# Gated block mixing trailing-mean pooling and causal convolution, with squared-ReLU MLP

A Trainium2 kernel in Tile, and a series of changes to it. Each change is traced through the code, then its result is given.

The kernel walks the 2048-token sequence in four blocks of 512 tokens, with features on the 128 partitions. Every weight tile of a `product` is loaded by DMA and split into a `hi` and a `lo` part, and `product` accumulates hi·hi, hi·lo and lo·hi matmuls in one PSUM bank per output tile. The depthwise convolution is the generator `conv_steps`, whose steps `bg` interleaves with the matmul phases of the mixer and the MLP. Norms take their sums of squares through matmuls, and `inv_rms` forms the inverse root on the Vector engine and broadcasts it through `rb`. Tile derives all semaphores from the reads and writes, and tiles of one tag share the slots of their pool in code order.

## The reference

~~~python
import jax, jax.numpy as jnp
from jax import lax
import numpy as np
D_MODEL = 1024
BATCH = 1
SEQ = 2048
DEPTH = 1
CHUNK = 64
POOL_WIDTH = D_MODEL // 2
POOL_GROUPS = 4
POOL_GROUP_DIM = POOL_WIDTH // POOL_GROUPS
POOL_WINDOWS = (2, 4, 8, 16)
CONV_WIDTH = D_MODEL // 2
CONV_K = 31
D_FF = 4 * D_MODEL
IN_COLS = POOL_WIDTH + 2 * CONV_WIDTH + 2 * D_MODEL
EPS = 1e-6
kernel_name = "hybrid_pool_conformer_conv_gated_block"
def rmsnorm(x, g):
    xf = x.astype(jnp.float32)
    y = xf * lax.rsqrt(jnp.mean(xf * xf, axis=-1, keepdims=True) + EPS)
    return (y * g.astype(jnp.float32)).astype(x.dtype)
def layernorm(x, g, b):
    xf = x.astype(jnp.float32)
    mu = jnp.mean(xf, axis=-1, keepdims=True)
    var = jnp.mean(jnp.square(xf - mu), axis=-1, keepdims=True)
    y = (xf - mu) * lax.rsqrt(var + EPS)
    return (y * g.astype(jnp.float32) + b.astype(jnp.float32)).astype(x.dtype)
def trailing_mean_minus_self(u, window):
    uf = u.astype(jnp.float32)
    c = jnp.cumsum(uf, axis=1)
    c_prev = jnp.pad(c, ((0, 0), (window, 0), (0, 0)))[:, : u.shape[1], :]
    count = jnp.minimum(jnp.arange(1, u.shape[1] + 1, dtype=jnp.float32), float(window))
    mean = (c - c_prev) / count[None, :, None]
    return (mean - uf).astype(u.dtype)
def pool_mixer(u, pool_w, pool_scale, w_pool_out):
    groups = jnp.split(u, POOL_GROUPS, axis=-1)
    pooled = jnp.stack([trailing_mean_minus_self(g, w) for g, w in zip(groups, POOL_WINDOWS)], axis=2)
    mixed = jnp.einsum('bsgc,gcd->bsgd', pooled, pool_w)
    mixed = mixed.reshape(u.shape) * pool_scale
    return mixed @ w_pool_out
def conformer_conv(glu_in, conv_w, conv_b, ln_g, ln_b, w_conv_out):
    a, gate = jnp.split(glu_in, 2, axis=-1)
    v = a * jax.nn.sigmoid(gate)
    rhs = conv_w.astype(v.dtype)[:, None, :]
    v = lax.conv_general_dilated(v, rhs, window_strides=(1,), padding=[(CONV_K - 1, 0)],
                                 dimension_numbers=('NWC', 'WIO', 'NWC'),
                                 feature_group_count=CONV_WIDTH) + conv_b
    v = layernorm(v, ln_g, ln_b)
    v = jax.nn.silu(v)
    return v @ w_conv_out
def setup_inputs(seed: int = 0) -> dict:
    key = jax.random.key(seed)
    ks = jax.random.split(key, 20)
    L, D = DEPTH, D_MODEL
    nrm = lambda k, shape, fan_in: jax.random.normal(k, shape, jnp.float32) * (fan_in ** -0.5)
    gain = lambda k, shape: 1.0 + 0.05 * jax.random.normal(k, shape, jnp.float32)
    return {
        "x": jax.random.normal(ks[0], (BATCH, SEQ, D), jnp.float32),
        "norm_mix_pre": gain(ks[1], (L, D)),
        "w_in": nrm(ks[2], (L, D, IN_COLS), D),
        "pool_w": nrm(ks[3], (L, POOL_GROUPS, POOL_GROUP_DIM, POOL_GROUP_DIM), POOL_GROUP_DIM),
        "pool_scale": gain(ks[4], (L, POOL_WIDTH)),
        "w_pool_out": nrm(ks[5], (L, POOL_WIDTH, D), POOL_WIDTH),
        "conv_w": nrm(ks[6], (L, CONV_K, CONV_WIDTH), CONV_K),
        "conv_b": 0.02 * jax.random.normal(ks[7], (L, CONV_WIDTH), jnp.float32),
        "conv_ln_g": gain(ks[8], (L, CONV_WIDTH)),
        "conv_ln_b": 0.02 * jax.random.normal(ks[9], (L, CONV_WIDTH), jnp.float32),
        "w_conv_out": nrm(ks[10], (L, CONV_WIDTH, D), CONV_WIDTH),
        "w_o": nrm(ks[11], (L, D, D), D),
        "norm_mix_post": gain(ks[12], (L, D)),
        "norm_mlp_pre": gain(ks[13], (L, D)),
        "w_up": nrm(ks[14], (L, D, D_FF), D),
        "w_down": nrm(ks[15], (L, D_FF, D), D_FF),
        "norm_mlp_post": gain(ks[16], (L, D)),
    }
def reference(x, norm_mix_pre, w_in, pool_w, pool_scale, w_pool_out, conv_w, conv_b,
              conv_ln_g, conv_ln_b, w_conv_out, w_o, norm_mix_post, norm_mlp_pre,
              w_up, w_down, norm_mlp_post):
    for l in range(DEPTH):
        h = rmsnorm(x, norm_mix_pre[l])
        proj = h @ w_in[l]
        u_pool, u_glu, g_a, g_b = jnp.split(
            proj, [POOL_WIDTH, POOL_WIDTH + 2 * CONV_WIDTH, POOL_WIDTH + 2 * CONV_WIDTH + D_MODEL], axis=-1)
        branch_a = pool_mixer(u_pool, pool_w[l], pool_scale[l], w_pool_out[l])
        branch_b = conformer_conv(u_glu, conv_w[l], conv_b[l], conv_ln_g[l], conv_ln_b[l], w_conv_out[l])
        merged = jax.nn.sigmoid(g_a) * branch_a + jax.nn.sigmoid(g_b) * branch_b
        x = x + rmsnorm(merged @ w_o[l], norm_mix_post[l])
        h = rmsnorm(x, norm_mlp_pre[l])
        f = jnp.square(jax.nn.relu(h @ w_up[l])) @ w_down[l]
        x = x + rmsnorm(f, norm_mlp_post[l])
    return x
_drawn_inputs = setup_inputs
def setup_inputs(seed=0):
    import zlib
    import numpy as np
    out = dict(_drawn_inputs(seed))
    spreads = {}
    factors = {'conv_b': 3.583, 'conv_ln_b': 6.818}
    for name, (base, spread) in spreads.items():
        noise = np.random.default_rng([zlib.crc32(name.encode()), seed]).standard_normal(out[name].shape)
        drawn = base * np.exp(spread * noise) if base else spread * noise
        out[name] = __import__('jax').numpy.asarray(drawn.astype(out[name].dtype))
    for name, factor in factors.items():
        out[name] = (out[name] * factor).astype(out[name].dtype)
    return out
~~~

## The kernel

This version passes the check below.

~~~python
from contextlib import ExitStack
import concourse.bass as bass
import concourse.tile as tile
from concourse import mybir
from concourse._compat import with_exitstack
from concourse.masks import make_identity
F32 = mybir.dt.float32
F32R = mybir.dt.float32r
I32 = mybir.dt.int32
AF = mybir.ActivationFunctionType
ALU = mybir.AluOpType
NOSYNC = mybir.DependencyInfo(mybir.DependencyClass.NoSync, mybir.DependencyReason.SCHED_ONLY)
P = 128
D = 1024
SEQ = 2048
T = 512
NB = SEQ // T
DC = D // P
CW = 512
CC = CW // P
TAPS = 31
DFF = 4096
WINDOWS = (2, 4, 8, 16)
HALO = 16
EPS = 1e-6
MAGIC = float(0x5F3759DF)
C_PRE = 0
C_PSC = 8
C_CB = 12
C_LG = 16
C_LB = 20
C_POST = 24
C_MPRE = 32
C_MPOST = 40
C_CNT = 48
C_CW = C_CNT + 4 * HALO
NCONST = C_CW + CC * TAPS
def f32(ap):
    return ap.bitcast(F32)
@with_exitstack
def block_kernel(
    ctx: ExitStack,
    tc: tile.TileContext,
    xt: bass.AP,
    w_in: bass.AP,
    w_pool: bass.AP,
    w_po: bass.AP,
    w_co: bass.AP,
    w_o: bass.AP,
    w_up: bass.AP,
    w_down: bass.AP,
    params: bass.AP,
    out: bass.AP,
):
    nc = tc.nc
    def pool(name, bufs, **kw):
        return ctx.enter_context(tc.tile_pool(name=name, bufs=bufs, **kw))
    PS = dict(space=bass.MemoryType.PSUM)
    p_const = pool("const", 1)
    p_a = pool("pa", 16)
    p_b = pool("pb", 16)
    p_x = pool("px", 16)
    p_acc = pool("pacc", 8)
    p_yz = pool("pyz", 9)
    p_tr = pool("ptr", 6)
    p_u = pool("pu", 2)
    p_s = pool("psc", 2)
    p_ss = pool("pss", 2)
    p_r = pool("prr", 2)
    p_dg = pool("pdg", 1)
    p_sm = pool("psm", 4)
    p_wr = pool("pwr", 2)
    p_wh = pool("pwh", 3)
    p_wl = pool("pwl", 3)
    ps_mm = pool("psmm", 5, **PS)
    ps_st = pool("psst", 1, **PS)
    ps_rb = pool("psrb", 2, **PS)
    seq = [0]
    def nm(s):
        seq[0] += 1
        return f"{s}_{seq[0]}"
    def mk(pl, tag, dt=F32, shape=(P, T)):
        return pl.tile(list(shape), dt, tag=tag, name=nm(tag))
    cst = p_const.tile([P, NCONST], F32, tag="cst", name="cst")
    nc.sync.dma_start(cst, params)
    ident = p_const.tile([P, P], F32, tag="ident", name="ident")
    make_identity(nc, ident)
    ones = p_const.tile([P, P], F32, tag="ones", name="ones")
    nc.gpsimd.memset(ones, 1.0)
    inv_d = p_const.tile([P, 1], F32, tag="invd", name="inv_d")
    nc.gpsimd.memset(inv_d, 1.0 / D)
    inv_c = p_const.tile([P, 1], F32, tag="invc", name="inv_c")
    nc.gpsimd.memset(inv_c, 1.0 / CW)
    mean_c = p_const.tile([P, P], F32, tag="meanc", name="mean_c")
    nc.gpsimd.memset(mean_c, 1.0 / CW)
    v = [p_const.tile([P, TAPS - 1 + T], F32, tag=f"v{c}", name=f"v{c}") for c in range(CC)]
    uh = [p_const.tile([P, HALO], F32, tag=f"uh{c}", name=f"uh{c}") for c in range(CC)]
    for c in range(CC):
        nc.gpsimd.memset(v[c][:, : TAPS - 1], 0.0)
        nc.gpsimd.memset(uh[c], 0.0)
    def col(i):
        return cst[:, i : i + 1]
    def load_w(src, n=D):
        raw = mk(p_wr, "wr", F32, (P, D))
        hi = mk(p_wh, "wh", F32R, (P, D))
        lo = mk(p_wl, "wl", F32R, (P, D))
        nc.sync.dma_start(raw[:, :n], src)
        nc.scalar.copy(hi[:, :n], raw[:, :n])
        nc.vector.tensor_tensor(lo[:, :n], raw[:, :n], f32(hi[:, :n]), op=ALU.subtract)
        return hi, lo
    def product(w, at, rhs):
        hi, lo = w
        ps = mk(ps_mm, "mm")
        n = len(rhs)
        for k, (xh, xl) in enumerate(rhs):
            wk = hi[:, (at + k) * P : (at + k + 1) * P]
            nc.tensor.matmul(ps, wk, xh, start=(k == 0), stop=False)
            nc.tensor.matmul(ps, wk, xl, start=False, stop=False)
        for k, (xh, _) in enumerate(rhs):
            wk = lo[:, (at + k) * P : (at + k + 1) * P]
            nc.tensor.matmul(ps, wk, xh, start=False, stop=(k == n - 1))
        return ps
    def split(src, pl, tag):
        hi = mk(pl, tag, F32R)
        lo = mk(pl, tag, F32R)
        nc.scalar.copy(hi, src)
        i = nc.vector.tensor_tensor(lo, src, f32(hi), op=ALU.subtract)
        return (hi, lo), i
    def add_square(ss, src, first):
        if first:
            nc.scalar.activation(ss, src, AF.Square)
        else:
            sq = mk(p_tr, "tr")
            nc.scalar.activation(sq, src, AF.Square)
            nc.vector.tensor_tensor(ss, ss, sq, op=ALU.add)
    def inv_rms(ss, inv_n):
        G = T // P
        st = mk(ps_st, "st", F32, (P, G))
        for g in range(G):
            nc.tensor.matmul(
                st[:, g : g + 1], ss[:, g * P : (g + 1) * P], inv_n, start=True, stop=True
            )
        a = mk(p_sm, "sa", F32, (P, G))
        nc.vector.tensor_scalar(a, st, EPS, None, op0=ALU.add)
        h = mk(p_sm, "sh", I32, (P, G))
        nc.vector.tensor_scalar(h, a.bitcast(I32), 1, None, op0=ALU.logical_shift_right)
        y = mk(p_sm, "sy", I32, (P, G))
        nc.vector.tensor_scalar(y, h, -1.0, MAGIC, op0=ALU.mult, op1=ALU.add)
        y = f32(y)
        for _ in range(3):
            t = mk(p_sm, "s1", F32, (P, G))
            nc.vector.tensor_tensor(t, y, y, op=ALU.mult)
            t2 = mk(p_sm, "s2", F32, (P, G))
            nc.vector.scalar_tensor_tensor(t2, t, -0.5, a, op0=ALU.mult, op1=ALU.mult)
            y2 = mk(p_sm, "sy", F32, (P, G))
            nc.vector.scalar_tensor_tensor(y2, t2, 1.5, y, op0=ALU.add, op1=ALU.mult)
            y = y2
        dg = mk(p_dg, "dg", F32)
        nc.vector.tensor_tensor(
            dg.rearrange("p (g q) -> p g q", g=G),
            ident.unsqueeze(1).to_broadcast([P, G, P]),
            y.unsqueeze(2).to_broadcast([P, G, P]),
            op=ALU.mult,
        )
        rb = mk(ps_rb, "rb")
        nc.tensor.matmul(rb, ones, dg, start=True, stop=True)
        return rb
    def load_x(b):
        x = []
        for c in range(DC):
            t = mk(p_x, "x")
            nc.sync.dma_start(t, xt[b, :, c * T : (c + 1) * T])
            x.append(t)
        return x
    def norm_in(x):
        ss = mk(p_ss, "ss")
        for c in range(DC):
            add_square(ss, x[c], c == 0)
        rb = inv_rms(ss, inv_d)
        r = mk(p_r, "r")
        nc.scalar.copy(r, rb)
        return r
    def normed(x, r, gain, pl, tag, after=None):
        h = []
        for c in range(DC):
            t = mk(p_tr, "tr")
            i = nc.vector.scalar_tensor_tensor(t, x[c], col(gain + c), r, op0=ALU.mult, op1=ALU.mult)
            if after is not None:
                tc.add_manual_dep(i.ins, after, NOSYNC, reason="slots")
            hc, _ = split(t, pl, tag)
            h.append(hc)
        return h
    def glu(h, first):
        for c in range(CC):
            if not first:
                nc.vector.tensor_copy(v[c][:, : TAPS - 1], v[c][:, T:])
            w = load_w(w_in[12 - CC + c])
            pg = product(w, 0, h)
            sg = mk(p_tr, "tr")
            nc.scalar.activation(sg, pg, AF.Sigmoid)
            w = load_w(w_in[4 + c])
            pa = product(w, 0, h)
            nc.vector.tensor_tensor(v[c][:, TAPS - 1 :], pa, sg, op=ALU.mult)
    def conv_steps(z):
        y = []
        for c in range(CC):
            acc = mk(p_yz, "yz")
            y.append(acc)
            for k in range(TAPS):
                wk = col(C_CW + c * TAPS + k)
                if k == 0:
                    nc.vector.tensor_scalar(
                        acc, v[c][:, :T], wk, col(C_CB + c), op0=ALU.mult, op1=ALU.add
                    )
                else:
                    nc.vector.scalar_tensor_tensor(
                        acc, v[c][:, k : k + T], wk, acc, op0=ALU.mult, op1=ALU.add
                    )
                yield
        sm = mk(p_ss, "ss")
        nc.vector.tensor_tensor(sm, y[0], y[1], op=ALU.add)
        for c in range(2, CC):
            nc.vector.tensor_tensor(sm, sm, y[c], op=ALU.add)
        mu = mk(ps_rb, "rb")
        nc.tensor.matmul(mu, mean_c, sm, start=True, stop=True)
        yield
        ss = mk(p_ss, "ss")
        for c in range(CC):
            nc.vector.tensor_tensor(y[c], y[c], mu, op=ALU.subtract)
            add_square(ss, y[c], c == 0)
            yield
        rb = inv_rms(ss, inv_c)
        yield
        for c in range(CC):
            nc.vector.tensor_tensor(y[c], y[c], rb, op=ALU.mult)
            sg = mk(p_tr, "tr")
            nc.scalar.activation(sg, y[c], AF.Sigmoid, scale=col(C_LG + c), bias=col(C_LB + c))
            ln = mk(p_tr, "tr")
            nc.scalar.activation(ln, y[c], AF.Identity, scale=col(C_LG + c), bias=col(C_LB + c))
            nc.vector.tensor_tensor(y[c], ln, sg, op=ALU.mult)
            zc, _ = split(y[c], p_yz, "yz")
            z.append(zc)
            yield
    def pooled(g, ps, first):
        w = WINDOWS[g]
        u = mk(p_u, "u", F32, (P, HALO + T))
        nc.vector.tensor_copy(u[:, :HALO], uh[g])
        nc.scalar.copy(u[:, HALO:], ps)
        nc.vector.tensor_copy(uh[g], u[:, T:])
        s, m = u, 1
        while m < w:
            lo = HALO - (w - 2 * m)
            s2 = mk(p_s, "s", F32, (P, HALO + T))
            nc.vector.tensor_tensor(
                s2[:, lo:], s[:, lo:], s[:, lo - m : HALO + T - m], op=ALU.add
            )
            s, m = s2, 2 * m
        if first:
            nc.vector.tensor_tensor(
                s[:, HALO : HALO + w],
                s[:, HALO : HALO + w],
                cst[:, C_CNT + g * HALO : C_CNT + g * HALO + w],
                op=ALU.mult,
            )
        t = mk(p_tr, "tr")
        nc.vector.scalar_tensor_tensor(
            t, s[:, HALO:], 1.0 / w, u[:, HALO:], op0=ALU.mult, op1=ALU.subtract
        )
        return t
    def mixer(b, h, z, pl, tag, bg):
        pw = load_w(w_pool, CW)
        pin = []
        for g in range(CC):
            ps = product(load_w(w_in[g]), 0, h)
            t = pooled(g, ps, b == 0)
            pin.append(split(t, pl, tag)[0])
            bg(7)
        mixed = []
        ma = []
        def mix(g):
            ps = product(pw, g, [pin[g]])
            hi, lo = mk(pl, tag, F32R), mk(pl, tag, F32R)
            nc.scalar.activation(hi, ps, AF.Copy, scale=col(C_PSC + g))
            nc.vector.scalar_tensor_tensor(
                lo, ps, col(C_PSC + g), f32(hi), op0=ALU.mult, op1=ALU.subtract
            )
            mixed.append((hi, lo))
        wpo = wco = None
        for m in range(DC):
            pg = product(load_w(w_in[12 + m]), 0, h)
            if m == 0:
                for g in range(CC):
                    mix(g)
            sg = mk(p_tr, "tr")
            nc.scalar.activation(sg, pg, AF.Sigmoid)
            if m % 2 == 0:
                wpo = load_w(w_po[m // 2])
            pa = product(wpo, CC * (m % 2), mixed)
            t = mk(p_acc, "acc")
            nc.vector.tensor_tensor(t, pa, sg, op=ALU.mult)
            ma.append(t)
            bg(14)
        bg(1000)
        merged = []
        last = None
        for m in range(DC):
            pg = product(load_w(w_in[20 + m]), 0, h)
            sg = mk(p_tr, "tr")
            nc.scalar.activation(sg, pg, AF.Sigmoid)
            if m % 2 == 0:
                wco = load_w(w_co[m // 2])
            pb = product(wco, CC * (m % 2), z)
            nc.vector.tensor_tensor(sg, pb, sg, op=ALU.mult)
            nc.vector.tensor_tensor(sg, sg, ma[m], op=ALU.add)
            hl, last = split(sg, pl, tag)
            merged.append(hl)
        return merged, last.ins.name
    def out_proj(merged):
        o = []
        ss = mk(p_ss, "ss")
        for m in range(DC):
            ps = product(load_w(w_o[m]), 0, merged)
            t = mk(p_acc, "acc")
            nc.scalar.copy(t, ps)
            add_square(ss, ps, m == 0)
            o.append(t)
        return o, ss
    def residual(x, o, ss, gain):
        rb = inv_rms(ss, inv_d)
        for m in range(DC):
            nc.vector.scalar_tensor_tensor(o[m], o[m], col(gain + m), rb, op0=ALU.mult, op1=ALU.mult)
            nc.vector.tensor_tensor(x[m], x[m], o[m], op=ALU.add)
            yield m
    def mlp(h2, pl, tag, bg, at_end):
        acc = []
        ss = None
        name = None
        for q in range(4):
            f = []
            for j in range(8):
                ps = product(load_w(w_up[8 * q + j]), 0, h2)
                t = mk(p_tr, "tr")
                nc.scalar.activation(t, ps, AF.Relu)
                nc.scalar.activation(t, t, AF.Square)
                hl, last = split(t, pl, tag)
                name = last.ins.name
                f.append(hl)
                bg(3)
            if q == 3:
                at_end(name)
                ss = mk(p_ss, "ss")
            for m in range(DC):
                ps = product(load_w(w_down[8 * q + m]), 0, f)
                if q == 0:
                    t = mk(p_acc, "acc")
                    acc.append(t)
                    nc.scalar.copy(t, ps)
                else:
                    nc.vector.tensor_tensor(acc[m], acc[m], ps, op=ALU.add)
                if q == 3:
                    add_square(ss, acc[m], m == 0)
                bg(3)
        return acc, ss
    A, B = (p_a, "a"), (p_b, "b")
    x = load_x(0)
    r = norm_in(x)
    h = normed(x, r, C_PRE, *A)
    glu(h, True)
    z = []
    conv = conv_steps(z)
    def bg(n):
        for _ in range(n):
            if next(conv, 0) == 0:
                break
    for b in range(NB):
        z_now = z
        merged, name = mixer(b, h, z_now, *B, bg)
        if b + 1 < NB:
            xn = load_x(b + 1)
            rn = norm_in(xn)
            hg = normed(xn, rn, C_PRE, *A, after=name)
        o, ss = out_proj(merged)
        ss2 = mk(p_ss, "ss")
        for m in residual(x, o, ss, C_POST):
            add_square(ss2, x[m], m == 0)
        h2 = normed(x, inv_rms(ss2, inv_d), C_MPRE, *B)
        if b + 1 < NB:
            glu(hg, False)
            z = []
            conv = conv_steps(z)
        nxt = []
        def at_end(name):
            if b + 1 < NB:
                nxt.extend(normed(xn, rn, C_PRE, *B, after=name))
        acc, ss = mlp(h2, *A, bg, at_end)
        bg(1000)
        for m in residual(x, acc, ss, C_MPOST):
            nc.sync.dma_start(out[b, :, m * T : (m + 1) * T], x[m])
        if b + 1 < NB:
            x, h = xn, nxt
        A, B = B, A
def kernel(**inputs):
    import numpy as np
    import concourse.bacc as bacc
    from concourse.bass_utils import run_bass_kernel_spmd
    g = {k: np.asarray(a)[0] for k, a in inputs.items()}
    def tiles(w):
        k, m = w.shape
        return w.reshape(k // P, P, m // P, P).transpose(2, 1, 0, 3)
    def pairs(w):
        return tiles(w).reshape(4, 2, P, 4, P).transpose(0, 2, 1, 3, 4)
    def cols(w):
        return w.reshape(-1, P).T
    counts = np.stack(
        [w / np.minimum(np.arange(1, HALO + 1, dtype=np.float32), w) for w in WINDOWS]
    ).astype(np.float32)
    params = np.concatenate(
        [
            cols(g["norm_mix_pre"]),
            cols(g["pool_scale"]),
            cols(g["conv_b"]),
            cols(g["conv_ln_g"]),
            cols(g["conv_ln_b"]),
            cols(g["norm_mix_post"]),
            cols(g["norm_mlp_pre"]),
            cols(g["norm_mlp_post"]),
            np.broadcast_to(counts.reshape(1, -1), (P, 4 * HALO)),
            g["conv_w"].reshape(TAPS, CC, P).transpose(2, 1, 0).reshape(P, CC * TAPS),
        ],
        axis=1,
    )
    arrays = {
        "xt": g["x"].reshape(NB, T, DC, P).transpose(0, 3, 2, 1).reshape(NB, P, DC * T),
        "w_in": tiles(g["w_in"]).reshape(28, P, D),
        "w_pool": g["pool_w"].transpose(1, 0, 2).reshape(P, CW),
        "w_po": pairs(g["w_pool_out"]).reshape(4, P, D),
        "w_co": pairs(g["w_conv_out"]).reshape(4, P, D),
        "w_o": tiles(g["w_o"]).reshape(8, P, D),
        "w_up": tiles(g["w_up"]).reshape(32, P, D),
        "w_down": np.stack([tiles(w) for w in g["w_down"].reshape(4, D, D)]).reshape(32, P, D),
        "params": params,
    }
    arrays = {k: np.ascontiguousarray(a) for k, a in arrays.items()}
    nc = bacc.Bacc("TRN2", target_bir_lowering=False, num_devices=1)
    args = [nc.dram_tensor(k, a.shape, F32, kind="ExternalInput").ap() for k, a in arrays.items()]
    args.append(nc.dram_tensor("out", (NB, P, DC * T), F32, kind="ExternalOutput").ap())
    with tile.TileContext(nc) as tc:
        block_kernel(tc, *args)
    r = run_bass_kernel_spmd(nc, [arrays], core_ids=[0])
    y = np.asarray(r.results[0]["out"]).reshape(NB, P, DC, T)
    return y.transpose(0, 3, 2, 1).reshape(1, SEQ, D)
~~~

## The check

Each version is built for the chip and then run in the instruction-level simulator with its race detector on. The run must end, and the outputs must be finite and agree with the reference within bounds. A version can fail by a data race (a PSUM bank conflict among them), a semaphore race, a deadlock, NaN or inf, wrong values, a read of memory that it has not written, or a refusal by the build. The simulator fills memory that was never written with NaN and refuses most reads of bytes that still belong to an earlier tile. Tile gives a tile its slot at its first write; tiles of one tag take their slots in the order in which the code first writes them, while other ready work may be reordered; a deadlock over slots is found when the kernel is built.

## Change 1, to the kernel above

~~~diff
--- before.py
+++ after.py
@@ -23,6 +23,7 @@
 WINDOWS = (2, 4, 8, 16)
 HALO = 16
 EPS = 1e-6
+AHEAD = 150
 MAGIC = float(0x5F3759DF)
 C_PRE = 0
 C_PSC = 8
@@ -101,25 +102,29 @@
     def col(i):
         return cst[:, i : i + 1]
     def load_w(src, n=D):
-        raw = mk(p_wr, "wr", F32, (P, D))
-        hi = mk(p_wh, "wh", F32R, (P, D))
-        lo = mk(p_wl, "wl", F32R, (P, D))
-        nc.sync.dma_start(raw[:, :n], src)
-        nc.scalar.copy(hi[:, :n], raw[:, :n])
-        nc.vector.tensor_tensor(lo[:, :n], raw[:, :n], f32(hi[:, :n]), op=ALU.subtract)
+        with tc.high_priority(offset=AHEAD):
+            raw = mk(p_wr, "wr", F32, (P, D))
+            hi = mk(p_wh, "wh", F32R, (P, D))
+            lo = mk(p_wl, "wl", F32R, (P, D))
+            nc.sync.dma_start(raw[:, :n], src)
+            nc.scalar.copy(hi[:, :n], raw[:, :n])
+            nc.vector.tensor_tensor(lo[:, :n], raw[:, :n], f32(hi[:, :n]), op=ALU.subtract)
         return hi, lo
-    def product(w, at, rhs):
-        hi, lo = w
-        ps = mk(ps_mm, "mm")
+    def product(w, at, rhs, lab="mm", c0=0, c1=T):
+        ps = ps_mm.tile([P, T], F32, tag="mm", name=nm(lab))
         n = len(rhs)
-        for k, (xh, xl) in enumerate(rhs):
-            wk = hi[:, (at + k) * P : (at + k + 1) * P]
-            nc.tensor.matmul(ps, wk, xh, start=(k == 0), stop=False)
-            nc.tensor.matmul(ps, wk, xl, start=False, stop=False)
-        for k, (xh, _) in enumerate(rhs):
-            wk = lo[:, (at + k) * P : (at + k + 1) * P]
-            nc.tensor.matmul(ps, wk, xh, start=False, stop=(k == n - 1))
-        return ps
+        order = [(0, k, p) for k in range(n - 1) for p in (0, 1)]
+        order += [(1, k, 0) for k in range(n - 1)]
+        order += [(0, n - 1, 0), (0, n - 1, 1), (1, n - 1, 0)]
+        for i, (wp, k, xp) in enumerate(order):
+            nc.tensor.matmul(
+                ps[:, c0:c1],
+                w[wp][:, (at + k) * P : (at + k + 1) * P],
+                rhs[k][xp][:, c0:c1],
+                start=(i == 0),
+                stop=(i == len(order) - 1),
+            )
+        return ps[:, c0:c1]
     def split(src, pl, tag):
         hi = mk(pl, tag, F32R)
         lo = mk(pl, tag, F32R)
@@ -195,11 +200,11 @@
             if not first:
                 nc.vector.tensor_copy(v[c][:, : TAPS - 1], v[c][:, T:])
             w = load_w(w_in[12 - CC + c])
-            pg = product(w, 0, h)
+            pg = product(w, 0, h, 'glug')
             sg = mk(p_tr, "tr")
             nc.scalar.activation(sg, pg, AF.Sigmoid)
             w = load_w(w_in[4 + c])
-            pa = product(w, 0, h)
+            pa = product(w, 0, h, 'glua')
             nc.vector.tensor_tensor(v[c][:, TAPS - 1 :], pa, sg, op=ALU.mult)
     def conv_steps(z):
         y = []
@@ -271,14 +276,14 @@
         pw = load_w(w_pool, CW)
         pin = []
         for g in range(CC):
-            ps = product(load_w(w_in[g]), 0, h)
+            ps = product(load_w(w_in[g]), 0, h, 'pool')
             t = pooled(g, ps, b == 0)
             pin.append(split(t, pl, tag)[0])
             bg(7)
         mixed = []
         ma = []
         def mix(g):
-            ps = product(pw, g, [pin[g]])
+            ps = product(pw, g, [pin[g]], 'mix')
             hi, lo = mk(pl, tag, F32R), mk(pl, tag, F32R)
             nc.scalar.activation(hi, ps, AF.Copy, scale=col(C_PSC + g))
             nc.vector.scalar_tensor_tensor(
@@ -287,7 +292,7 @@
             mixed.append((hi, lo))
         wpo = wco = None
         for m in range(DC):
-            pg = product(load_w(w_in[12 + m]), 0, h)
+            pg = product(load_w(w_in[12 + m]), 0, h, 'ga')
             if m == 0:
                 for g in range(CC):
                     mix(g)
@@ -295,7 +300,7 @@
             nc.scalar.activation(sg, pg, AF.Sigmoid)
             if m % 2 == 0:
                 wpo = load_w(w_po[m // 2])
-            pa = product(wpo, CC * (m % 2), mixed)
+            pa = product(wpo, CC * (m % 2), mixed, 'A')
             t = mk(p_acc, "acc")
             nc.vector.tensor_tensor(t, pa, sg, op=ALU.mult)
             ma.append(t)
@@ -304,12 +309,12 @@
         merged = []
         last = None
         for m in range(DC):
-            pg = product(load_w(w_in[20 + m]), 0, h)
+            pg = product(load_w(w_in[20 + m]), 0, h, 'gb')
             sg = mk(p_tr, "tr")
             nc.scalar.activation(sg, pg, AF.Sigmoid)
             if m % 2 == 0:
                 wco = load_w(w_co[m // 2])
-            pb = product(wco, CC * (m % 2), z)
+            pb = product(wco, CC * (m % 2), z, 'B')
             nc.vector.tensor_tensor(sg, pb, sg, op=ALU.mult)
             nc.vector.tensor_tensor(sg, sg, ma[m], op=ALU.add)
             hl, last = split(sg, pl, tag)
@@ -319,7 +324,7 @@
         o = []
         ss = mk(p_ss, "ss")
         for m in range(DC):
-            ps = product(load_w(w_o[m]), 0, merged)
+            ps = product(load_w(w_o[m]), 0, merged, 'wo')
             t = mk(p_acc, "acc")
             nc.scalar.copy(t, ps)
             add_square(ss, ps, m == 0)
~~~

The change issues each `load_w` at a raised priority and rewrites `product` to run its matmuls from one `order` list over a column range, with a label for the tile name. Two things are to be checked: whether `order` accumulates each of the three partial products once per `k` under a single `start` and `stop`, and whether the weight tiles in `p_wr`, `p_wh` and `p_wl` obtain slots without a circular wait.

For eight pairs in `rhs`, `order` holds `(0, k, 0)` and `(0, k, 1)` for k = 0 to 6, then `(1, k, 0)` for k = 0 to 6, then the three entries of k = 7: 24 matmuls. With `w` as `(hi, lo)` they are hi·hi, hi·lo and lo·hi, once per `k`. `start` is true only at `i == 0` and `stop` only at the last entry. With one pair, as in `mix`, the two leading lists are empty and three entries remain. Every entry writes the same 512 fp32 columns, one bank, so the first overwrites and the others add.

A `raw` slot is free after the subtract into `lo`; `hi` and `lo` are free after their last product. First writes of a tag keep code order whatever the priority. The longest holders are `pw`, which leaves two slots for the `w_in` tiles until `mix`, and `wpo` or `wco`, with one `w_in` load between their two products. Each slot wait ends with a subtract or a product that stands earlier in the code and reads only weights loaded before it, so no circle forms.

Verdict: it passes the check.

Result: the version passed the check.

## Change 2, on top of change 1

~~~diff
--- before.py
+++ after.py
@@ -24,6 +24,7 @@
 HALO = 16
 EPS = 1e-6
 AHEAD = 150
+URGENT = 1000
 MAGIC = float(0x5F3759DF)
 C_PRE = 0
 C_PSC = 8
@@ -62,8 +63,9 @@
     p_b = pool("pb", 16)
     p_x = pool("px", 16)
     p_acc = pool("pacc", 8)
-    p_yz = pool("pyz", 9)
-    p_tr = pool("ptr", 6)
+    p_yz = pool("pyz", 8)
+    p_tr = pool("ptr", 5)
+    p_sg = pool("psg", 3)
     p_u = pool("pu", 2)
     p_s = pool("psc", 2)
     p_ss = pool("pss", 2)
@@ -139,6 +141,9 @@
             nc.scalar.activation(sq, src, AF.Square)
             nc.vector.tensor_tensor(ss, ss, sq, op=ALU.add)
     def inv_rms(ss, inv_n):
+        with tc.high_priority(offset=URGENT):
+            return inv_rms_(ss, inv_n)
+    def inv_rms_(ss, inv_n):
         G = T // P
         st = mk(ps_st, "st", F32, (P, G))
         for g in range(G):
@@ -201,7 +206,7 @@
                 nc.vector.tensor_copy(v[c][:, : TAPS - 1], v[c][:, T:])
             w = load_w(w_in[12 - CC + c])
             pg = product(w, 0, h, 'glug')
-            sg = mk(p_tr, "tr")
+            sg = mk(p_sg, "sg")
             nc.scalar.activation(sg, pg, AF.Sigmoid)
             w = load_w(w_in[4 + c])
             pa = product(w, 0, h, 'glua')
@@ -291,18 +296,25 @@
             )
             mixed.append((hi, lo))
         wpo = wco = None
-        for m in range(DC):
-            pg = product(load_w(w_in[12 + m]), 0, h, 'ga')
-            if m == 0:
+        sgs = {}
+        LAG = 2
+        for m in range(DC + LAG):
+            if m < DC:
+                pg = product(load_w(w_in[12 + m]), 0, h, "ga")
+                sg = mk(p_sg, "sg")
+                nc.scalar.activation(sg, pg, AF.Sigmoid)
+                sgs[m] = sg
+            if m == LAG - 1:
                 for g in range(CC):
                     mix(g)
-            sg = mk(p_tr, "tr")
-            nc.scalar.activation(sg, pg, AF.Sigmoid)
+            m -= LAG
+            if m < 0:
+                continue
             if m % 2 == 0:
                 wpo = load_w(w_po[m // 2])
-            pa = product(wpo, CC * (m % 2), mixed, 'A')
+            pa = product(wpo, CC * (m % 2), mixed, "A")
             t = mk(p_acc, "acc")
-            nc.vector.tensor_tensor(t, pa, sg, op=ALU.mult)
+            nc.vector.tensor_tensor(t, pa, sgs.pop(m), op=ALU.mult)
             ma.append(t)
             bg(14)
         bg(1000)
@@ -343,7 +355,7 @@
         for q in range(4):
             f = []
             for j in range(8):
-                ps = product(load_w(w_up[8 * q + j]), 0, h2)
+                ps = product(load_w(w_up[8 * q + j]), 0, h2, 'up')
                 t = mk(p_tr, "tr")
                 nc.scalar.activation(t, ps, AF.Relu)
                 nc.scalar.activation(t, t, AF.Square)
@@ -355,7 +367,7 @@
                 at_end(name)
                 ss = mk(p_ss, "ss")
             for m in range(DC):
-                ps = product(load_w(w_down[8 * q + m]), 0, f)
+                ps = product(load_w(w_down[8 * q + m]), 0, f, 'down')
                 if q == 0:
                     t = mk(p_acc, "acc")
                     acc.append(t)
@@ -385,14 +397,14 @@
             rn = norm_in(xn)
             hg = normed(xn, rn, C_PRE, *A, after=name)
         o, ss = out_proj(merged)
+        if b + 1 < NB:
+            glu(hg, False)
+            z = []
+            conv = conv_steps(z)
         ss2 = mk(p_ss, "ss")
         for m in residual(x, o, ss, C_POST):
             add_square(ss2, x[m], m == 0)
         h2 = normed(x, inv_rms(ss2, inv_d), C_MPRE, *B)
-        if b + 1 < NB:
-            glu(hg, False)
-            z = []
-            conv = conv_steps(z)
         nxt = []
         def at_end(name):
             if b + 1 < NB:
~~~

The change resizes `p_yz` and `p_tr`, adds `p_sg`, raises the priority of `inv_rms`, delays the pool-branch products by `LAG`, and moves `glu` ahead of `residual`. Two things are to be checked: whether `p_yz` has a slot for every "yz" tile live at the last `split` in `conv_steps`, and whether `p_sg` has a slot for every gate held in `sgs` across the delay.

`conv_steps` holds four `acc` tiles in `y`, and each final `split(y[c], p_yz, "yz")` adds a `hi` and a `lo`. `y[c]` is read by both instructions of its split, so it is free only after `lo` is written. After c = 0, 1 and 2 the pool holds six tiles of `z` and `y[3]`, which is seven. The `hi` of c = 3 takes the eighth slot, and its `lo` needs a ninth from `pool("pyz", 8)`.

That `lo` is written by `nc.vector.tensor_tensor(lo, src, f32(hi), op=ALU.subtract)`, whose `src` is `y[3]`, so `y[3]` stays until the subtract runs. The other seven tiles belong to `z` and stay until the eight products labelled `'B'` have read them. Already the first of those reads `z[3][1]`, the unwritten `lo`. The subtract waits for a slot, and every holder waits for the subtract.

In `p_sg`, gates m, m + 1 and m + 2 are live when gate m is multiplied, and `sgs.pop(m)` ends it before gate m + 3: three slots suffice. The circle in `pyz` remains.

Verdict: it deadlocks.

Result: the version deadlocked.

~~~text
DeadlockException: Deadlock detected!
Tile x_1186_6318 (needed by I-6319, InstDMACopy from kernel.py::182) is waiting for a slot of tag 'x' of pool 'px' (bufs=16); all of that tag's slots are held by x_1_146, x_2_148, x_335_1824, x_336_1826, x_337_1828, x_338_1830, x_339_1832, x_340_1834, x_341_1836, x_342_1838, x_3_150, x_4_152, x_5_154, x_6_156, x_7_158, x_8_160.
Tile u_1011_5373 (needed by I-5374, InstTensorCopy from kernel.py::257) is waiting for a slot of tag 'u' of pool 'pu' (bufs=2); all of that tag's slots are held by u_1001_5328, u_992_5285.
Tile yz_258_1381 (needed by I-1383, InstTensorTensor from kernel.py::134) is waiting for a slot of tag 'yz' of pool 'pyz' (bufs=8); all of that tag's slots are held by yz_207_1174, yz_245_1350, yz_246_1351, yz_249_1360, yz_250_1361, yz_253_1370, yz_254_1371, yz_257_1380.
[cut]
~~~

## Change 3, on top of change 1

This one passes the check and is taken as given; a later change starts from it.

~~~diff
--- before.py
+++ after.py
@@ -283,7 +283,7 @@
         mixed = []
         ma = []
         def mix(g):
-            ps = product(pw, g, [pin[g]], 'mix')
+            ps = product(pw, g, [pin[g]])
             hi, lo = mk(pl, tag, F32R), mk(pl, tag, F32R)
             nc.scalar.activation(hi, ps, AF.Copy, scale=col(C_PSC + g))
             nc.vector.scalar_tensor_tensor(
@@ -292,7 +292,7 @@
             mixed.append((hi, lo))
         wpo = wco = None
         for m in range(DC):
-            pg = product(load_w(w_in[12 + m]), 0, h, 'ga')
+            pg = product(load_w(w_in[12 + m]), 0, h)
             if m == 0:
                 for g in range(CC):
                     mix(g)
@@ -343,7 +343,7 @@
         for q in range(4):
             f = []
             for j in range(8):
-                ps = product(load_w(w_up[8 * q + j]), 0, h2)
+                ps = product(load_w(w_up[8 * q + j]), 0, h2, 'up')
                 t = mk(p_tr, "tr")
                 nc.scalar.activation(t, ps, AF.Relu)
                 nc.scalar.activation(t, t, AF.Square)
@@ -355,7 +355,7 @@
                 at_end(name)
                 ss = mk(p_ss, "ss")
             for m in range(DC):
-                ps = product(load_w(w_down[8 * q + m]), 0, f)
+                ps = product(load_w(w_down[8 * q + m]), 0, f, 'down')
                 if q == 0:
                     t = mk(p_acc, "acc")
                     acc.append(t)
~~~

## Change 4, to the kernel above

~~~diff
--- before.py
+++ after.py
@@ -190,10 +190,9 @@
             hc, _ = split(t, pl, tag)
             h.append(hc)
         return h
-    def glu(h, first):
+    def glu(h):
         for c in range(CC):
-            if not first:
-                nc.vector.tensor_copy(v[c][:, : TAPS - 1], v[c][:, T:])
+            nc.vector.tensor_copy(v[c][:, : TAPS - 1], v[c][:, T:])
             w = load_w(w_in[12 - CC + c])
             pg = product(w, 0, h)
             sg = mk(p_tr, "tr")
@@ -365,7 +364,7 @@
     x = load_x(0)
     r = norm_in(x)
     h = normed(x, r, C_PRE, *A)
-    glu(h, True)
+    glu(h)
     z = []
     conv = conv_steps(z)
     def bg(n):
@@ -385,7 +384,7 @@
             add_square(ss2, x[m], m == 0)
         h2 = normed(x, inv_rms(ss2, inv_d), C_MPRE, *B)
         if b + 1 < NB:
-            glu(hg, False)
+            glu(hg)
             z = []
             conv = conv_steps(z)
         nxt = []
~~~

The change removes the `first` argument of `glu`, so the copy of the tail of `v[c]` into its first `TAPS - 1` columns runs on every call. Two things are to be checked: whether `v[c][:, T:]` has been written before the first call copies it, and whether `v[c][:, : TAPS - 1]` holds zeros when `conv_steps` reads it for the first block.

Each `v[c]` has `TAPS - 1 + T` = 542 columns. Before the first call of `glu`, the only write to it is `nc.gpsimd.memset(v[c][:, : TAPS - 1], 0.0)`, columns 0 to 29. `v[c][:, T:]` is columns 512 to 541. Their writer is the multiply into `v[c][:, TAPS - 1 :]`, which stands at the end of the same iteration, after the copy. In the first call with c = 0, `nc.vector.tensor_copy(v[c][:, : TAPS - 1], v[c][:, T:])` therefore reads 30 columns of `v0` that nothing has written. The check refuses that read.

The same copy overwrites the zeros in columns 0 to 29. `conv_steps` reads `v[c][:, k : k + T]` for k = 0 to 30, so the first 30 tokens of block 0 would take left-over bytes where the causal padding must be zero. On a chip those bytes are whatever was left there, and unless they are zero its first tokens would be wrong. The read comes first, since the copy meets the unwritten columns before any tap uses its result. On later calls the previous `glu` has filled the tail.

Verdict: it reads memory that it has not written, or goes out of bounds.

Result: the version read memory that it had not written, or went out of bounds.

~~~text
RuntimeError: Attempt to read data for sbuf tensor v0_127 (id: 12) accessed memory that's uninitialized
~~~

## Change 5, on top of change 3

~~~diff
--- before.py
+++ after.py
@@ -24,6 +24,7 @@
 HALO = 16
 EPS = 1e-6
 AHEAD = 150
+URGENT = 1000
 MAGIC = float(0x5F3759DF)
 C_PRE = 0
 C_PSC = 8
@@ -63,12 +64,12 @@
     p_x = pool("px", 16)
     p_acc = pool("pacc", 8)
     p_yz = pool("pyz", 9)
-    p_tr = pool("ptr", 6)
+    p_tr = pool("ptr", 5)
+    p_sg = pool("psg", 3)
     p_u = pool("pu", 2)
     p_s = pool("psc", 2)
     p_ss = pool("pss", 2)
     p_r = pool("prr", 2)
-    p_dg = pool("pdg", 1)
     p_sm = pool("psm", 4)
     p_wr = pool("pwr", 2)
     p_wh = pool("pwh", 3)
@@ -139,6 +140,9 @@
             nc.scalar.activation(sq, src, AF.Square)
             nc.vector.tensor_tensor(ss, ss, sq, op=ALU.add)
     def inv_rms(ss, inv_n):
+        with tc.high_priority(offset=URGENT):
+            return inv_rms_(ss, inv_n)
+    def inv_rms_(ss, inv_n):
         G = T // P
         st = mk(ps_st, "st", F32, (P, G))
         for g in range(G):
@@ -160,7 +164,7 @@
             y2 = mk(p_sm, "sy", F32, (P, G))
             nc.vector.scalar_tensor_tensor(y2, t2, 1.5, y, op0=ALU.add, op1=ALU.mult)
             y = y2
-        dg = mk(p_dg, "dg", F32)
+        dg = mk(p_tr, "tr")
         nc.vector.tensor_tensor(
             dg.rearrange("p (g q) -> p g q", g=G),
             ident.unsqueeze(1).to_broadcast([P, G, P]),
@@ -201,7 +205,7 @@
                 nc.vector.tensor_copy(v[c][:, : TAPS - 1], v[c][:, T:])
             w = load_w(w_in[12 - CC + c])
             pg = product(w, 0, h, 'glug')
-            sg = mk(p_tr, "tr")
+            sg = mk(p_sg, "sg")
             nc.scalar.activation(sg, pg, AF.Sigmoid)
             w = load_w(w_in[4 + c])
             pa = product(w, 0, h, 'glua')
@@ -283,7 +287,7 @@
         mixed = []
         ma = []
         def mix(g):
-            ps = product(pw, g, [pin[g]])
+            ps = product(pw, g, [pin[g]], 'mix')
             hi, lo = mk(pl, tag, F32R), mk(pl, tag, F32R)
             nc.scalar.activation(hi, ps, AF.Copy, scale=col(C_PSC + g))
             nc.vector.scalar_tensor_tensor(
@@ -300,7 +304,7 @@
             nc.scalar.activation(sg, pg, AF.Sigmoid)
             if m % 2 == 0:
                 wpo = load_w(w_po[m // 2])
-            pa = product(wpo, CC * (m % 2), mixed, 'A')
+            pa = product(wpo, CC * (m % 2), mixed)
             t = mk(p_acc, "acc")
             nc.vector.tensor_tensor(t, pa, sg, op=ALU.mult)
             ma.append(t)
@@ -309,7 +313,7 @@
         merged = []
         last = None
         for m in range(DC):
-            pg = product(load_w(w_in[20 + m]), 0, h, 'gb')
+            pg = product(load_w(w_in[20 + m]), 0, h)
             sg = mk(p_tr, "tr")
             nc.scalar.activation(sg, pg, AF.Sigmoid)
             if m % 2 == 0:
@@ -385,14 +389,14 @@
             rn = norm_in(xn)
             hg = normed(xn, rn, C_PRE, *A, after=name)
         o, ss = out_proj(merged)
+        if b + 1 < NB:
+            glu(hg, False)
+            z = []
+            conv = conv_steps(z)
         ss2 = mk(p_ss, "ss")
         for m in residual(x, o, ss, C_POST):
             add_square(ss2, x[m], m == 0)
         h2 = normed(x, inv_rms(ss2, inv_d), C_MPRE, *B)
-        if b + 1 < NB:
-            glu(hg, False)
-            z = []
-            conv = conv_steps(z)
         nxt = []
         def at_end(name):
             if b + 1 < NB:
~~~

The change puts `dg` in `p_tr`, cuts that pool to five slots, gives the gates of `glu` a pool `p_sg`, raises the priority of `inv_rms`, moves `glu` ahead of `residual`, and relabels products. Two things are to be checked: whether every "tr" tile, `dg` included, obtains a slot without a circular wait, and whether the moved `glu` overwrites `v` only after the previous `conv_steps` has read it.

"tr" tiles get slots in code order, so the raised priority cannot move `dg` past an earlier one. `sq`, `t` and the conv pair `sg`, `ln` end within a few instructions. `dg` ends with the matmul into `rb`, whose two PSUM slots are freed by readers of earlier code. The mixer's `sg` waits for `pa` or `pb`: `mixed` comes from `pin`, and `z` is completed by `bg(1000)`, both ahead of the `sg` that needs them. The `t` of `normed` waits for slots of `h`, `merged` or `h2`, released by products traced earlier. Every holder waits backwards, at most two tiles feed one instruction, and five slots suffice. The pools take 206.125 of 208 KiB of SBUF.

The moved `glu` follows `mixer`, where `bg(1000)` has traced all 124 tap instructions of the old generator. Tile orders the new copy and multiply into `v[c]` behind those reads. The new `conv_steps` first advances when `mlp` calls `bg`, after `glu`. `mixer` has already used the old list through `z_now`, so rebinding `z` loses nothing.

Verdict: it passes the check.

Result: the version passed the check.

## Change 6, on top of change 1

This one passes the check and is taken as given; later changes start from it.

~~~diff
--- before.py
+++ after.py
@@ -24,6 +24,7 @@
 HALO = 16
 EPS = 1e-6
 AHEAD = 150
+URGENT = 1000
 MAGIC = float(0x5F3759DF)
 C_PRE = 0
 C_PSC = 8
@@ -63,12 +64,12 @@
     p_x = pool("px", 16)
     p_acc = pool("pacc", 8)
     p_yz = pool("pyz", 9)
-    p_tr = pool("ptr", 6)
+    p_tr = pool("ptr", 5)
+    p_sg = pool("psg", 3)
     p_u = pool("pu", 2)
     p_s = pool("psc", 2)
     p_ss = pool("pss", 2)
     p_r = pool("prr", 2)
-    p_dg = pool("pdg", 1)
     p_sm = pool("psm", 4)
     p_wr = pool("pwr", 2)
     p_wh = pool("pwh", 3)
@@ -139,6 +140,9 @@
             nc.scalar.activation(sq, src, AF.Square)
             nc.vector.tensor_tensor(ss, ss, sq, op=ALU.add)
     def inv_rms(ss, inv_n):
+        with tc.high_priority(offset=URGENT):
+            return inv_rms_(ss, inv_n)
+    def inv_rms_(ss, inv_n):
         G = T // P
         st = mk(ps_st, "st", F32, (P, G))
         for g in range(G):
@@ -160,7 +164,7 @@
             y2 = mk(p_sm, "sy", F32, (P, G))
             nc.vector.scalar_tensor_tensor(y2, t2, 1.5, y, op0=ALU.add, op1=ALU.mult)
             y = y2
-        dg = mk(p_dg, "dg", F32)
+        dg = mk(p_tr, "tr")
         nc.vector.tensor_tensor(
             dg.rearrange("p (g q) -> p g q", g=G),
             ident.unsqueeze(1).to_broadcast([P, G, P]),
@@ -201,7 +205,7 @@
                 nc.vector.tensor_copy(v[c][:, : TAPS - 1], v[c][:, T:])
             w = load_w(w_in[12 - CC + c])
             pg = product(w, 0, h, 'glug')
-            sg = mk(p_tr, "tr")
+            sg = mk(p_sg, "sg")
             nc.scalar.activation(sg, pg, AF.Sigmoid)
             w = load_w(w_in[4 + c])
             pa = product(w, 0, h, 'glua')
@@ -291,18 +295,25 @@
             )
             mixed.append((hi, lo))
         wpo = wco = None
-        for m in range(DC):
-            pg = product(load_w(w_in[12 + m]), 0, h, 'ga')
-            if m == 0:
+        sgs = {}
+        LAG = 2
+        for m in range(DC + LAG):
+            if m < DC:
+                pg = product(load_w(w_in[12 + m]), 0, h, "ga")
+                sg = mk(p_sg, "sg")
+                nc.scalar.activation(sg, pg, AF.Sigmoid)
+                sgs[m] = sg
+            if m == LAG - 1:
                 for g in range(CC):
                     mix(g)
-            sg = mk(p_tr, "tr")
-            nc.scalar.activation(sg, pg, AF.Sigmoid)
+            m -= LAG
+            if m < 0:
+                continue
             if m % 2 == 0:
                 wpo = load_w(w_po[m // 2])
-            pa = product(wpo, CC * (m % 2), mixed, 'A')
+            pa = product(wpo, CC * (m % 2), mixed, "A")
             t = mk(p_acc, "acc")
-            nc.vector.tensor_tensor(t, pa, sg, op=ALU.mult)
+            nc.vector.tensor_tensor(t, pa, sgs.pop(m), op=ALU.mult)
             ma.append(t)
             bg(14)
         bg(1000)
@@ -385,14 +396,14 @@
             rn = norm_in(xn)
             hg = normed(xn, rn, C_PRE, *A, after=name)
         o, ss = out_proj(merged)
+        if b + 1 < NB:
+            glu(hg, False)
+            z = []
+            conv = conv_steps(z)
         ss2 = mk(p_ss, "ss")
         for m in residual(x, o, ss, C_POST):
             add_square(ss2, x[m], m == 0)
         h2 = normed(x, inv_rms(ss2, inv_d), C_MPRE, *B)
-        if b + 1 < NB:
-            glu(hg, False)
-            z = []
-            conv = conv_steps(z)
         nxt = []
         def at_end(name):
             if b + 1 < NB:
~~~

## Change 7, on top of change 6

~~~diff
--- before.py
+++ after.py
@@ -64,12 +64,13 @@
     p_x = pool("px", 16)
     p_acc = pool("pacc", 8)
     p_yz = pool("pyz", 9)
-    p_tr = pool("ptr", 5)
+    p_tr = pool("ptr", 6)
     p_sg = pool("psg", 3)
     p_u = pool("pu", 2)
     p_s = pool("psc", 2)
     p_ss = pool("pss", 2)
     p_r = pool("prr", 2)
+    p_dg = pool("pdg", 1)
     p_sm = pool("psm", 4)
     p_wr = pool("pwr", 2)
     p_wh = pool("pwh", 3)
@@ -164,7 +165,7 @@
             y2 = mk(p_sm, "sy", F32, (P, G))
             nc.vector.scalar_tensor_tensor(y2, t2, 1.5, y, op0=ALU.add, op1=ALU.mult)
             y = y2
-        dg = mk(p_tr, "tr")
+        dg = mk(p_dg, "dg", F32)
         nc.vector.tensor_tensor(
             dg.rearrange("p (g q) -> p g q", g=G),
             ident.unsqueeze(1).to_broadcast([P, G, P]),
~~~

The change returns `dg` from `p_tr` to a one-slot pool `p_dg` and sets `p_tr` to six slots, while `p_sg` keeps its three. Two things are to be checked: whether all pools together fit in the SBUF bytes available per partition, and whether the single `dg` slot is released by the matmul into `rb` before the next `inv_rms` writes it.

In KiB per partition, `p_const` takes 11.25 once each tile is padded to 32 bytes. `p_a`, `p_b` and `p_x` take 32 each, `p_acc` 16, `p_yz` 18, `p_tr` with six slots 12, and `p_sg` 6. `p_u` and `p_s` take 4.125 each, `p_ss` and `p_r` 4 each, `p_dg` 2. `p_sm` holds five tags of four padded slots, 0.625. `p_wr` takes 8 and `p_wh` 12. That is 198.125 before `p_wl = pool("pwl", 3)`, which asks for three 4 KiB tiles: 210.125 in all. The Trainium skill's page on SBUF gives 224 KiB less 16 KiB of descriptor scratch, 208. The version it starts from stood at 206.125; one more "tr" slot and the `dg` slot add 4. The last SBUF pool does not fit.

The single `dg` is read only by `nc.tensor.matmul(rb, ones, dg, start=True, stop=True)`, and the next `inv_rms` writes it after that matmul has released the slot. That place is in order, but pools are allocated before anything is scheduled, so the build stops at `pwl`.

Verdict: the build refuses it.

Result: the version was refused by the build.

~~~text
ValueError: Not enough space for pool "pwl" with 12 kb per partition, max_allocated=0 in MemoryType.SB. There was 9.71875 kb per partition left
  Pool allocated at kernel.py:59
  line 465, in kernel: block_kernel(tc, *args)
~~~

## Change 8, on top of change 6

~~~diff
--- before.py
+++ after.py
@@ -64,7 +64,7 @@
     p_x = pool("px", 16)
     p_acc = pool("pacc", 8)
     p_yz = pool("pyz", 9)
-    p_tr = pool("ptr", 5)
+    p_tr = pool("ptr", 6)
     p_sg = pool("psg", 3)
     p_u = pool("pu", 2)
     p_s = pool("psc", 2)
@@ -354,7 +354,7 @@
         for q in range(4):
             f = []
             for j in range(8):
-                ps = product(load_w(w_up[8 * q + j]), 0, h2)
+                ps = product(load_w(w_up[8 * q + j]), 0, h2, 'up')
                 t = mk(p_tr, "tr")
                 nc.scalar.activation(t, ps, AF.Relu)
                 nc.scalar.activation(t, t, AF.Square)
@@ -366,7 +366,7 @@
                 at_end(name)
                 ss = mk(p_ss, "ss")
             for m in range(DC):
-                ps = product(load_w(w_down[8 * q + m]), 0, f)
+                ps = product(load_w(w_down[8 * q + m]), 0, f, 'down')
                 if q == 0:
                     t = mk(p_acc, "acc")
                     acc.append(t)
~~~

The change raises `p_tr` from five slots to six and passes labels to the two `product` calls in `mlp`. Two things are to be checked: whether "tr" tiles, `dg` among them, obtain the six slots without a circular wait, and whether the pools, with `p_sg` and the padding of each tile counted, fit in the SBUF bytes available per partition.

`dg` and the other "tr" tiles take slots in code order. `dg` is freed by the matmul into `rb`; the other tiles are freed by adds, splits and multiplies that depend only on earlier code. One more slot closes no circle, and the labels reach only `name=nm(lab)`.

The bytes decide. Padded to 32 bytes per partition, the tiles of `p_const` take 960 for `cst`, 1536 for three 128-column tiles, 64 for `inv_d` and `inv_c`, 8704 for `v` and 256 for `uh`: 11,520. `p_sm` has five tags of four slots at 32, or 640. The 2 KiB slots number 48 in `p_a`, `p_b` and `p_x`, 8 in `p_acc`, 9 in `p_yz`, 6 in `p_tr`, 3 in `p_sg`, 2 in `p_ss` and 2 in `p_r`: 78, or 159,744. `p_u` and `p_s` take 8448, `p_wr` and `p_wh` 20,480. The sum is 200,832.

Of 208 KiB, 212,992 bytes, at most 12,160 remain for `p_wl`, whose three slots need 12,288. The pool is at least 128 bytes short and is refused.

Verdict: the build refuses it.

Result: the version was refused by the build.

~~~text
ValueError: Not enough space for pool "pwl" with 12 kb per partition, max_allocated=0 in MemoryType.SB. There was 11.71875 kb per partition left
  Pool allocated at kernel.py:59
  line 464, in kernel: block_kernel(tc, *args)
~~~

## Change 9, on top of change 6

~~~diff
--- before.py
+++ after.py
@@ -63,7 +63,7 @@
     p_b = pool("pb", 16)
     p_x = pool("px", 16)
     p_acc = pool("pacc", 8)
-    p_yz = pool("pyz", 9)
+    p_yz = pool("pyz", 8)
     p_tr = pool("ptr", 5)
     p_sg = pool("psg", 3)
     p_u = pool("pu", 2)
@@ -354,7 +354,7 @@
         for q in range(4):
             f = []
             for j in range(8):
-                ps = product(load_w(w_up[8 * q + j]), 0, h2)
+                ps = product(load_w(w_up[8 * q + j]), 0, h2, 'up')
                 t = mk(p_tr, "tr")
                 nc.scalar.activation(t, ps, AF.Relu)
                 nc.scalar.activation(t, t, AF.Square)
@@ -366,7 +366,7 @@
                 at_end(name)
                 ss = mk(p_ss, "ss")
             for m in range(DC):
-                ps = product(load_w(w_down[8 * q + m]), 0, f)
+                ps = product(load_w(w_down[8 * q + m]), 0, f, 'down')
                 if q == 0:
                     t = mk(p_acc, "acc")
                     acc.append(t)
~~~

The change reduces `p_yz` from nine slots to eight and passes labels to the two `product` calls in `mlp`. Two things are to be checked: whether the new labels leave the tag and slots of the `ps_mm` tiles unchanged, and whether `p_yz` has a slot for every "yz" tile live while `conv_steps` splits its last `y[c]` into `z`.

In `product`, `lab` is used only in `name=nm(lab)`, while the tile keeps `tag="mm"`. The strings `'up'` and `'down'` are the fourth positional argument, so `c0` and `c1` stay 0 and `T`. The five banks of `ps_mm` are used as they were.

In the last loop of `conv_steps`, `y[c]` is the source of both instructions in its `split` and is freed only when `lo` is written. Once c = 0 to 2 are done, "yz" holds three `hi`, `lo` pairs and `y[3]`, seven tiles. The `hi` of c = 3 makes eight, the whole of `pool("pyz", 8)`, and the subtract in `split` must write a ninth.

The subtract waits for a slot. `y[3]` cannot leave, because the subtract still reads it. The seven tiles of `z` leave only when all eight products labelled `'B'` have read them, and each of those reads `rhs[3][1]`, the `lo` that the subtract has not written. No product can finish, no slot comes free, and the subtract never runs.

Verdict: it deadlocks.

Result: the version deadlocked.

~~~text
DeadlockException: Deadlock detected!
Tile x_1186_6315 (needed by I-6316, InstDMACopy from kernel.py::181) is waiting for a slot of tag 'x' of pool 'px' (bufs=16); all of that tag's slots are held by x_1_143, x_2_145, x_335_1821, x_336_1823, x_337_1825, x_338_1827, x_339_1829, x_340_1831, x_341_1833, x_342_1835, x_3_147, x_4_149, x_5_151, x_6_153, x_7_155, x_8_157.
Tile u_1011_5370 (needed by I-5371, InstTensorCopy from kernel.py::256) is waiting for a slot of tag 'u' of pool 'pu' (bufs=2); all of that tag's slots are held by u_1001_5325, u_992_5282.
Tile yz_258_1378 (needed by I-1380, InstTensorTensor from kernel.py::133) is waiting for a slot of tag 'yz' of pool 'pyz' (bufs=8); all of that tag's slots are held by yz_207_1171, yz_245_1347, yz_246_1348, yz_249_1357, yz_250_1358, yz_253_1367, yz_254_1368, yz_257_1377.
[cut]
~~~
